# A change to a kernel

A Trainium2 kernel in Tile. Each change is traced through the code before it is run; then its result is given, and at the end why.

## The inputs

From the reference program:

~~~python
D_MODEL = 1024
BATCH = 1
SEQ = 256
DEPTH = 4
N_MIXERS = 3
RET_HEADS = 4
RET_DK = D_MODEL // RET_HEADS
RET_DV = 2 * RET_DK
RET_CHUNK = 128
GN_EPS = 1e-5
LRU_WIDTH = (5 * D_MODEL) // 4
LRU_BLOCKS = 10
LRU_BLOCK_DIM = LRU_WIDTH // LRU_BLOCKS
CONV_WIDTH = 4
LRU_C = 8.0
MLA_HEADS = 8
MLA_NOPE = 128
MLA_ROPE = 64
MLA_V = 128
MLA_Q_RANK = 384
MLA_KV_RANK = 256
ATTN_BLOCK = 128
D_FF = 4 * D_MODEL
ROPE_BASE = 10000.0
LN_EPS = 1e-5
RMS_EPS = 1e-6
ALPHA = (2.0 * DEPTH) ** 0.25
BETA = (8.0 * DEPTH) ** -0.25
N_RET = (DEPTH + 2) // 3
N_LRU = (DEPTH + 1) // 3
N_MLA = DEPTH // 3
DEPTH_2 = 1
GRID_W = 64
DILATED_GROUPS = ((128, 1), (512, 4), (2048, 16))
N_GROUPS_A = len(DILATED_GROUPS)
HEADS_PER_GROUP_A = 8
HEAD_DIM_A = 64
N_HEADS_A = N_GROUPS_A * HEADS_PER_GROUP_A
GROUP_WIDTH_A = HEADS_PER_GROUP_A * HEAD_DIM_A
A_QKV_WIDTH = 3 * N_HEADS_A * HEAD_DIM_A
BAND_BLK = 64
N_HEADS_B = 8
N_KV_B = 2
GQA_GROUP_B = N_HEADS_B // N_KV_B
HEAD_DIM_B = 128
def setup_inputs(seed=0):
    out = dict(first_inputs(seed))
    for name, value in second_inputs(seed + 1).items():
        if name != "x":
            out[name + "_2"] = value
    return out
def setup_inputs(seed=0):
    import zlib
    import numpy as np
    out = dict(_drawn_inputs(seed))
    spreads = {}
    factors = {'ret_gn_g': 8.0,
     'lru_conv_b': 8.0,
     'lru_b_a': 8.0,
     'lru_b_x': 8.0,
     'mla_q_norm': 8.0,
     'mla_kv_norm': 8.0,
     'mla_w_uq': 3.061,
     'mix_norm_2': 6.994,
     'b_gate_2': 8.0,
     'q_norm_2': 8.0,
     'k_norm_2': 8.0,
     'ffn2_norm_2': 2.87}
    for name, (base, spread) in spreads.items():
        noise = np.random.default_rng([zlib.crc32(name.encode()), seed]).standard_normal(out[name].shape)
        drawn = base * np.exp(spread * noise) if base else spread * noise
        out[name] = __import__('jax').numpy.asarray(drawn.astype(out[name].dtype))
    for name, factor in factors.items():
        out[name] = (out[name] * factor).astype(out[name].dtype)
    return out
~~~

## The kernel

This version passes the check below. Parts that the changes do not touch are left out, as marked.

~~~python
from contextlib import ExitStack
import numpy as np
import concourse.bass as bass
import concourse.tile as tile
from concourse import mybir
from concourse._compat import with_exitstack
F32 = mybir.dt.float32
F32R = mybir.dt.float32r
I32 = mybir.dt.int32
AF = mybir.ActivationFunctionType
ALU = mybir.AluOpType
AX = mybir.AxisListType
PSUM = bass.MemoryType.PSUM
DRAM = bass.MemoryType.DRAM
P = 128
S = 256
D = 1024
KD = D // P
ALPHA = 8.0 ** 0.25
LN_EPS = 1e-5
RMS_EPS = 1e-6
# ... lines 22 to 32 left out
TAIL = {("mlp", 0): 4, ("mlp", 1): 4, ("mlp", 2): 4, ("mlp", 3): 6, ("ffn", 1): 4, ("ffn", 2): 4}
# ... lines 34 to 49 left out
def _r(a, n):
    return list(range(a, a + n))
def _stream():
    out = []
    def add(seg, name, layer, r0, kk, runs):
        out.append((seg, name, layer, r0, kk, tuple(runs)))
    def mlp(i):
        seg = f"mlp{i}"
        nf = DFF // P
        for j in range(nf + MLP_LAG):
            if j < nf:
                add(seg, "mlp_w1", i, 0, KD, [(j * P, P)])
            if j >= MLP_LAG:
                add(seg, "mlp_w2", i, (j - MLP_LAG) * P, 1, [(0, D)])
    def ret(j):
        seg = f"ret{j}"
        def proj(h):
            for part in "vgqk" if h == 0 else "vqkg":
                if part in "vg":
                    for c in range(4):
                        add(seg, "ret_w_in", j, c * 256, 2, [(2048 * (1 + "vg".index(part)) + h * 512, 512)])
                else:
                    for c in range(2):
                        add(seg, "ret_w_in", j, 0, KD, [("qk".index(part) * 1024 + h * 256 + c * P, P)])
        def wo(h):
            for c in range(4):
                add(seg, "ret_w_o", j, (4 * h + c) * P, 1, [(0, D)])
# ... lines 77 to 81 left out
    def lru():
        for step, j in LRU_STEPS:
            j = int(j)
            for c in range(2):
                if step == "R":
                    add("lru", "lru_w_in", 0, 0, KD, [(1280 + (2 * j + c) * P, P)])
                elif step == "G":
                    add("lru", "lru_w_in", 0, 0, KD, [((2 * j + c) * P, P)])
                elif step == "W":
                    add("lru", "lru_w_o", 0, (2 * j + c) * P, 1, [(0, D)])
    def mla():
        for w, blocks in (((384, 320), (3, 3, 2)), ((0, 384), (2, 2, 2, 2))):
            for c, kk in enumerate(blocks):
                add("mla", "mla_w_in", 0, sum(blocks[:c]) * P, kk, [w])
        for u, n in MLA_STEPS:
# ... lines 97 to 99 left out
            elif u == "v":
                add("mla", "mla_w_ukv", 0, 0, 2, [(h * 256 + P, P) for h in _r(4 * n, 4)])
            elif u == "o":
                add("mla", "mla_w_o", 0, n * P, 1, [(0, D)])
            elif u in "qr":
# ... lines 105 to 110 left out
        for k in range(4, KD):
            add("mla", "mla_w_o", 0, k * P, 1, [(0, D)])
    def ffn(n):
        seg = f"ffn{n}"
        nf = DFF2 // P
        lag = FFN_LAG
        for j in range(nf + lag):
            if j < nf:
                add(seg, f"ffn{n}_w1_2", 0, 0, KD, [(j * P, P)])
                add(seg, f"ffn{n}_w3_2", 0, 0, KD, [(j * P, P)])
            if j >= lag:
                add(seg, f"ffn{n}_w2_2", 0, (j - lag) * P, 1, [(0, D)])
    def mix():
        o1 = 4608
        bproj = [(n, c) for n in MIX_B for c in range(4)]
        for n, c in bproj:
            add("mix", "w_in_2", 0, c * 256, 2, [(o1 + n * 512, 512)])
        for u, *k in MIX_STEPS:
            if u not in "qkvgAB" or k[0] in "ab":
                continue
            k = [int(c) for c in k]
            if u in "qk":
                p, g = k
                add("mix", "w_in_2", 0, 0, KD, [("qk".index(u) * 1536 + g * 512 + p * P, P)])
            elif u == "v":
                p, c = k
                add("mix", "w_in_2", 0, c * 256, 2,
                    [(3072 + g * 512 + p * P, P) for g in range(3)])
            elif u == "g":
                f, b = k
                add("mix", "w_in_2", 0, 0, KD, [(6144 + b * 1024 + f * P, P)])
            else:
                n = "ab"[u == "B"]
                add("mix", f"w_branch_{n}_2", 0, 0, 4 if u == "A" else 8, [(k[0] * P, P)])
        for k in range(KD):
            add("mix", "w_out_2", 0, k * P, 1, [(0, D)])
# ... lines 147 to 154 left out
    ffn(1)
    mix()
    ffn(2)
# ... lines 158 to 164 left out
WHOLE = {n for n, e in enumerate(STREAM) if e[1] == "lru_w_o" and e[3] // (2 * P) in LRU_WHOLE}
# ... lines 166 to 183 left out
def _consts():
    i = np.arange(P)
    c = {}
    c["ident"] = np.eye(P)
# ... lines 188 to 227 left out
def kernel_body(ctx, tc, d, out, dbg=None):
    nc = tc.nc
    ctx.enter_context(tc.manual_schedule())
    nv, ns, ng, nt = nc.vector, nc.scalar, nc.gpsimd, nc.tensor
    const = ctx.enter_context(tc.tile_pool(name="const", bufs=1))
    rawp = ctx.enter_context(tc.tile_pool(name="rawp", bufs=RAW_BUFS))
    hlp = ctx.enter_context(tc.tile_pool(name="hlp", bufs=HL_BUFS))
    xp = ctx.enter_context(tc.tile_pool(name="xp", bufs=2))
    xtp = ctx.enter_context(tc.tile_pool(name="xtp", bufs=1))
    gbp = ctx.enter_context(tc.tile_pool(name="gbp", bufs=1))
    sm = ctx.enter_context(tc.tile_pool(name="sm", bufs=4))
    accp = ctx.enter_context(tc.tile_pool(name="accp", bufs=1, space=PSUM))
    pp = ctx.enter_context(tc.tile_pool(name="pp", bufs=4, space=PSUM))
    drp = ctx.enter_context(tc.tile_pool(name="drp", bufs=1, space=DRAM))
    def stt(o, a, s, b, op0, op1):
        nv.scalar_tensor_tensor(out=o, in0=a, scalar=s, in1=b, op0=op0, op1=op1)
    def tt(o, a, b, op, eng=None):
# ... lines 245 to 252 stand in the diff
        nt.matmul(out=o, lhsT=a, rhs=b, start=start, stop=stop)
    MUL, ADD, SUB, MAX = ALU.mult, ALU.add, ALU.subtract, ALU.max
    def psb(name="pp"):
        return pp.tile([P, 512], F32, tag="pp", name=name)
    def split(src, h, l):
        ns.copy(out=h, in_=src)
        tt(l, src, h.bitcast(F32), SUB)
    seg_off = {}
    offs = []
    for e in STREAM:
        offs.append(seg_off.get(e[0], 0))
        seg_off[e[0]] = offs[-1] + P * _width(e)
    st = {"i": 0, "dma": 0, "split": 0, "base": 0, "pin": False, "raw": {}, "hl": {},
          "late": None, "soon": 0, "whole": [], "ahead": SPLIT_AHEAD, "then": []}
    NS = len(STREAM)
    def pump(i, n_dma=DMA_AHEAD):
        n_dma, n_split = min(i + n_dma, NS), min(i + st["ahead"], NS)
        n_split = min(n_split, st["base"] + HL_BUFS)
        while True:
# ... lines 272 to 275 left out
                t = rawp.tile([P, CMAX], F32, tag="raw", name="raw")
# ... lines 277 to 297 left out
            ns.copy(out=hl[:, 0, :c], in_=t[:, :c])
            low = (hl[:, 1, :c], t[:, :c], hl[:, 0, :c].bitcast(F32), SUB)
            if st["late"] is None or k < st["soon"]:
                tt(*low)
# ... lines 302 to 305 left out
    def then(f, *a):
        st["then"].append((f, a))
    def flush():
        old, st["then"] = st["then"], []
        for f, a in old:
            f(*a)
    def low_next(n):
        for _, low in (st["late"] or ())[:n]:
            tt(*low)
        if st["late"]:
            st["late"] = st["late"][n:]
    def low_parts(late, soon=0):
        st["soon"] = st["i"] + soon
        old, st["late"] = st["late"] or [], [] if late else None
        for k, low in old:
            if late and k >= st["soon"]:
                st["late"].append((k, low))
            else:
                tt(*low)
# ... lines 325 to 342 left out
    def ws(ps, ch, xT, kk, c0=0, first=True, last=True):
        h, l = ch
        for k in range(kk):
# ... lines 346 to 348 left out
            mm(ps, l[:, k, w], xT[:, k, 0, :], False, last and k == kk - 1)
    def ws2(bank, ch, xT, kk, c0=0):
# ... lines 351 to 355 left out
    def ws2_sum(bank, o):
        nv.tensor_reduce(out=o, in_=bank.rearrange("p (a n) -> p n a", a=2), axis=AX.X, op=ADD)
    def xs(ps, ch, xT, t, k0, kk, first, last, w0=0, w=None):
# ... lines 359 to 361 left out
        for k in range(kk):
            mm(ps, xT[:, k0 + k, 0, tok], h[:, k, w0:w1], first and k == 0, False)
            mm(ps, xT[:, k0 + k, 0, tok], l[:, k, w0:w1], False, False)
            mm(ps, xT[:, k0 + k, 1, tok], h[:, k, w0:w1], False, last and k == kk - 1)
    def xs_front(items, xT):
# ... lines 367 to 369 left out
        def part(t, c, passes):
            tok = slice(t * P, (t + 1) * P)
            _, k0, kk, outs, last = items[c]
            for k in range(kk):
                for ps, w0, w in outs[t]:
                    for x_, w_ in passes:
                        mm(ps, xT[:, k0 + k, x_, tok], chs[c][w_][:, k, w0:w0 + w],
                           k0 == k == x_ == w_ == 0, last and w_ == 1 and k + 1 == kk)
        for t in range(2):
            for c in range(len(chs)):
                part(t, c, ((0, 0), (1, 0)))
                if t == 0 and c >= len(chs) - 2:
                    yield
# ... lines 383 to 390 left out
    def acc_new():
        return [[accp.tile([P, 512], F32, tag=f"a{t}{n}", name=f"a{t}{n}") for n in range(2)]
                for t in range(2)]
    def down(acc, t, hid, ch, first, last, perm=False):
# ... lines 395 to 397 left out
        halves = [(acc[t][n], slice(n * 512, (n + 1) * 512)) for n in range(2)]
        for o, w in halves:
            mm(o, a, h[:, 0, w], first, False)
            mm(o, a, l[:, 0, w], False, False)
            mm(o, b, h[:, 0, w], False, last)
    def down_tail(acc, get_item, n_items, perm=False):
# ... lines 404 to 406 left out
        for t in range(2):
            tok = slice(t, S, 2) if perm else slice(t * P, (t + 1) * P)
            for n in range(2):
                w = slice(n * 512, (n + 1) * 512)
                for j, (hid, (h, l)) in enumerate(items):
                    if t == 1 and n == 1 and j >= n_items - 2:
# ... lines 413 to 415 left out
                        yield acc[t]
# ... lines 417 to 420 left out
            yield acc[t]
        pin(False)
    def front(names, xT, banks, done, stops=(2, 4)):
# ... lines 424 to 426 left out
        for g in range(2):
            for n, (ch, ps) in enumerate(out):
                for k in range(4 * g, 4 * g + 4):
                    mm(ps[:, 0:S], ch[0][:, k], xT[:, k, :, 0:P], k == 0, False)
                if g == 1 and n in stops:
                    yield
        low_next(2)
        for ch, ps in out:
            for k in range(4):
                mm(ps[:, S:2 * S], ch[0][:, k], xT[:, k, :, P:S], False, False)
        for n, (ch, ps) in enumerate(out):
# ... lines 438 to 452 left out
    def front_sum(ps, o):
        nv.tensor_reduce(out=o.rearrange("p (t n) -> p t n", t=2),
                         in_=ps.rearrange("p (t a n) -> p t n a", t=2, a=2), axis=AX.X, op=ADD)
    def front_banks():
        n = [0]
        def bank():
            n[0] += 1
            if n[0] > 2:
                return psb("fr")
            tag = f"a0{n[0] - 1}"
            return accp.tile([P, 512], F32, tag=tag, name=tag)
        return bank
    def new_x(t):
        return xp.tile([P, D], F32, tag=f"x{t}", name=f"x{t}")
    cs = {}
    def consts(pool, part, eng=nc.gpsimd):
        cs[part] = pool.tile([P, CARR[part].shape[1]], F32, name=f"cs{part}")
        eng.dma_start(out=cs[part], in_=d[f"consts{part}"])
# ... lines 471 to 473 left out
    idle = gbp.tile([P, D], F32, tag="gB", name="gB")[:, :S]
    nv.memset(idle, 0.0)
    x = [new_x(t) for t in range(2)]
# ... lines 477 to 483 left out
    def idle_mm(n):
        ps = accp.tile([P, 512], F32, tag="a11", name="a11")
# ... lines 486 to 489 left out
    ident = C("ident")
    mhalf = const.tile([P, 16], F32, name="mhalf")
    nv.memset(mhalf, -0.5)
    def rsqrt(o, v, mul, add):
        n = v.shape[-1]
        e = sm.tile([P, 16], F32, tag="ve", name="ve")
        ts2(e[:, :n], v, mul, add, MUL, ADD)
        tt(o, e[:, :n], mhalf[:, :n], ALU.pow, ng)
    def to_xT(xT, y, t, halves=(0, 1)):
        for g in halves:
            if t == 0:
                ps = psb("trp")
            else:
                ps = accp.tile([P, 512], F32, tag=f"a1{g}", name=f"a1{g}")
            ps = ps.rearrange("p (k n) -> p k n", k=4)
            for k in range(4):
                nt.transpose(ps[:, k], y[:, (4 * g + k) * P:(4 * g + k + 1) * P], ident)
# ... lines 507 to 509 left out
        return xtp.tile([P, KD, 2, S], F32R, tag="xT", name="xT")
    def rows(name, idx, pool, tag):
        g = pool.tile([P, D], F32, tag=tag, name=tag)
        nc.gpsimd.dma_start(out=g, in_=d[name][idx].partition_broadcast(P))
        return g
    halves = [slice(0, 512), slice(512, 1024)]
    def post_ln(x, acc_t, t, g, b):
        z = new_x(t)
        bs = sm.tile([P, 2, 6], F32, tag="bs", name="bs")
        for n, w in enumerate(halves):
            stt(z[:, w], x[:, w], ALPHA, acc_t[n], MUL, ADD)
            nv.bn_stats(out=bs[:, n], in_=z[:, w])
            if n == 0:
                yield
        mv = sm.tile([P, 2], F32, tag="mv", name="mv")
        nv.bn_aggr(out=mv, in_=bs)
        rs = sm.tile([P, 1], F32, tag="rs", name="rs")
        rsqrt(rs, mv[:, 1:2], 1.0, LN_EPS)
        for w in halves:
            stt(z[:, w], z[:, w], mv[:, 0:1], g[:, w], SUB, MUL)
            stt(z[:, w], z[:, w], rs, b[:, w], MUL, ADD)
        return z
    def residual(x, acc_t, t, c):
        z = new_x(t)
        for n, w in enumerate(halves):
            stt(z[:, w], acc_t[n], c, x[:, w], MUL, ADD)
# ... lines 536 to 541 stand in the diff
        for n, w in enumerate(halves):
            act(o[:, w], x[:, w], AF.Square, accum_out=ss[:, n:n + 1])
        tt(ss[:, 0:1], ss[:, 0:1], ss[:, 1:2], ADD)
        rs = sm.tile([P, 1], F32, tag="rs", name="rs")
        rsqrt(rs, ss[:, 0:1], 1.0 / D, RMS_EPS)
        for w in halves:
            stt(o[:, w], x[:, w], rs, g[:, w], MUL, MUL)
        return o
    tabs = ctx.enter_context(ExitStack())
    tabp = tabs.enter_context(tc.tile_pool(name="tabp", bufs=1, side="right"))
    trig = {}
    sins = tabp.tile([P, S], F32, name="sins")
    sp2 = tabp.tile([P, 10], F32, name="sp2")
    spn = tabp.tile([P, 10], F32, name="spn")
    hb = tabp.tile([P, 2, 10], F32, name="hb")
    C1 = 6.28125
    C2 = float(np.float32(np.float16(2 * np.pi - C1)))
# ... lines 559 to 565 left out
    def late_inputs():
# ... lines 567 to 570 left out
        nv.memset(rb[32:33], 1.0)
        nc.sync.dma_start(out=rb[0:32], in_=d["rel_bias_2"])
    def angles(k):
        if k == "r":
            nv.tensor_copy(out=pf, in_=pi_)
        ang = trg.tile([P, S], F32, name="ang")
        ts1(ang, pf, C("inv" + k), MUL)
# ... lines 578 to 583 left out
        for step in range(9):
            yield
            for n_, r_, sh, o in both:
                if step == 0:
                    ts2(n_, ang, float(1 / (2 * np.pi)), sh, MUL, ADD)
                elif step == 1:
                    ts1(n_, n_, MAGIC, ADD)
                elif step == 2:
                    ts1(n_, n_, -MAGIC, ADD)
                elif step < 6:
                    stt(r_, n_, -(C1, C2, C3)[step - 3], ang if step == 3 else r_, MUL, ADD)
                elif step == 6:
                    ts2(r_, r_, float(np.pi / 2) * (sh > 0), PI, ADD, ALU.min)
                elif step == 7:
                    ts1(r_, r_, -PI, MAX)
                else:
                    act(o, r_, AF.Sin)
        if k == "m":
            ts1(sins, trig["sinm"], C("sgn"), MUL)
    def gate_tables():
# ... lines 604 to 609 left out
        ts1(ab, lam, -1.0, MUL)
        tt(ab, ab, lam, MAX)
        act(ex, ab, AF.Exp, scale=-1.0)
        ts1(s_, ex, 2.0, ADD)
        nv.reciprocal(out=s_, in_=s_)
        tt(s_, s_, ex, MUL)
        tt(q_, s_, s_, MUL)
        nv.memset(po, 1.0 / 17)
        for n in (15, 13, 11, 9, 7, 5, 3, 1):
            tt(po, po, q_, MUL)
            ts1(po, po, 1.0 / n, ADD)
        tt(po, po, s_, MUL)
        ts2(ab, lam, -1.0, 0.0, MUL, MAX)
        ts1(po, po, 4.0, MUL)
        stt(sp2, ab, 2.0, po, MUL, ADD)
        ts1(spn, sp2, -2.0, MUL)
        ts1(hb[:, 0], V("lru_b_a", 0, 10), 0.5, MUL)
        ts1(hb[:, 1], V("lru_b_x", 0, 10), 0.5, MUL)
# ... lines 628 to 631 left out
    def tables():
        yield from angles("m")
        yield
        gate_tables()
        yield from bias_vectors()
# ... lines 637 to 641 left out
    def mlp(i, xT, perm=False, hook=None):
        nf = DFF // P
        tail = TAIL["mlp", i]
        with tc.tile_pool(name="mlpp", bufs=5) as mp:
            hid = {}
            def evac(j, r):
                h = mp.tile([P, 2, 2, S], F32R, tag="h", name="h")
                act(r, r, AF.Relu)
                act(r, r, AF.Square)
                ns.copy(out=h[:, :, 0], in_=r)
                then(tt, h[:, :, 1], r, h[:, :, 0].bitcast(F32), SUB)
                hid[j - 1], hid[j] = h[:, 0], h[:, 1]
            sums = {}
            def done(j, ps):
                if j % 2 == 0:
                    sums[0] = mp.tile([P, 2, S], F32, tag="su", name="su", bufs=3)
                front_sum(ps, sums[0][:, j % 2])
                if j % 2 == 1:
                    then(evac, j, sums[0])
            yield from front(["mlp_w1"] * FRONT, xT, front_banks(), done)
            acc = acc_new()
            for j in range(FRONT, nf + MLP_LAG):
                if hook:
                    hook(j)
                if j < nf:
                    ch = get("mlp_w1")
                    ps = psb()
                    ws2(ps, ch, xT, KD)
                    if j % 2 == 0:
                        su = mp.tile([P, 2, S], F32, tag="su", name="su", bufs=3)
                    ws2_sum(ps, su[:, j % 2])
                    if j % 2 == 1:
                        then(evac, j, su)
# ... lines 675 to 679 left out
            yield from down_tail(acc, lambda j: (hid[nf - tail + j], get("mlp_w2")), tail, perm)
    def ret(j, xT, hook=None):
        with tc.tile_pool(name="retp", bufs=2) as rp:
            hd = {}
            def rope(h, a, nm):
# ... lines 685 to 687 left out
                tt(o, a, cos[:, None, :].to_broadcast([P, 2, S]), MUL)
                for c, op in ((0, SUB), (1, ADD)):
                    tt(b, a[:, 1 - c], sin, MUL)
                    tt(o[:, c], o[:, c], b, op)
                hd[h, nm] = o
            def qk(h, nm, mid=None):
                a = rp.tile([P, 512], F32, tag="ra", name="ra")
                a = a.rearrange("p (c n) -> p c n", c=2)
                for c in range(2):
                    ps = psb()
# ... lines 698 to 701 left out
                then(rope, h, a, nm)
            def vg(h, nm, mid=None, ps=None, c0=0):
                ps = ps or [psb() for _ in range(2)]
# ... lines 705 to 716 left out
            def vg_out(h, nm, ps):
# ... lines 718 to 721 left out
                for t in range(2):
                    if nm == "v":
                        split(ps[t], o[:, t, 0], o[:, t, 1])
                    else:
                        act(o[:, t], ps[t], AF.Tanh, scale=0.5)
                        stt(o[:, t], o[:, t], 1.0, ps[t], ADD, MUL)
                hd[h, nm] = o
            def st_a(h):
                q, k = hd.pop((h, "q")), hd.pop((h, "k"))
                ps = psb()
# ... lines 732 to 736 left out
                tt(s_, ps[:, :384], C("dec", h * 384, 384), MUL)
# ... lines 738 to 740 left out
            def st_b(h):
                s_t, v = hd.pop((h, "s")), hd.pop((h, "v"))
                parts = []
                for t in range(2):
                    ps = psb()
# ... lines 746 to 749 left out
                    bs = sm.tile([P, 6], F32, tag="bs6", name="bs6")
                    mv = sm.tile([P, 2], F32, tag="mv", name="mv")
                    rs = sm.tile([P, 1], F32, tag="rs", name="rs")
                    nm = sm.tile([P, 1], F32, tag="nm", name="nm")
                    nv.bn_stats(out=bs, in_=ps)
                    nv.bn_aggr(out=mv, in_=bs)
                    rsqrt(rs, mv[:, 1:2], 4.0, 4.0 * LN_EPS)
                    parts.append((ps, mv, rs, nm))
                then(st_n, h, parts)
            def st_n(h, parts):
                y = rp.tile([P, 2, 512], F32, tag="y", name="y", bufs=1)
                for t, (ps, mv, rs, nm) in enumerate(parts):
# ... lines 762 to 764 left out
            def st_y(h):
                y, g = hd[h, "y"], hd.pop((h, "g"))
                for t in range(2):
                    tt(y[:, t], y[:, t], g[:, t], MUL)
            def st_c(h):
                y = hd.pop((h, "y"))
                yT = rp.tile([P, 4, 2, S], F32R, tag="yT", name="yT")
                for c2 in range(2):
                    ps = psb("trp")
                    for t in range(2):
                        for c in range(2):
                            nt.transpose(ps[:, c * S + t * P:c * S + t * P + P],
                                         y[:, t, (2 * c2 + c) * P:(2 * c2 + c + 1) * P], ident)
# ... lines 778 to 821 left out
    def lru(xT):
        with tc.tile_pool(name="lrup", bufs=2) as lp:
# ... lines 824 to 893 left out
            def done(n, ps):
# ... lines 895 to 897 left out
                front_sum(ps, gs[:, c] if j == 1 else xcs[j // 2][:, c])
                if c == j == 1:
                    gelu_a(0, gs)
            yield from front(["lru_w_in"] * 6, xT, front_banks(), done)
            acc = acc_new()
            for step, j in LRU_STEPS[3:-2]:
                j = int(j)
                pump(st["i"] + 2)
                if step in "RG":
                    ps = psb().rearrange("p (c n) -> p c n", c=2)
# ... lines 908 to 913 left out
                elif step == "W":
# ... lines 915 to 925 left out
                elif step == "V":
                    conv(j, xcs.pop(j))
                else:
                    {"C": step_c, "S": step_s, "D": step_d, "F": finish, "g": gelu_b}[step](j)
            yield from down_tail(acc, lambda j: (yTs[3 + j // 2][:, j % 2], get("lru_w_o")), 4)
    def mla(xT):
        scale = 192.0 ** -0.5
        with tc.tile_pool(name="mlap", bufs=2) as ap:
            pk, pq = ([psb() for _ in range(2)] for _ in range(2))
# ... lines 935 to 941 left out
            ssk, ssq = (sm.tile([P, 2], F32, tag="ss2", name="ss2") for _ in range(2))
            def square(t, ps, a, b, ss):
                act(cns[t][:, a:b], ps[t][:, :(b - a) * P], AF.Square, accum_out=ss[:, t:t + 1])
            def latents(ps, a, b, ss, g):
                w = (b - a) * P
                rs = sm.tile([P, 2], F32, tag="rs2", name="rs2")
                rsqrt(rs, ss, 1.0 / w, RMS_EPS)
# ... lines 949 to 951 left out
            def shared():
                for t in range(2):
                    pe = pk[t][:, 256:320]
                    a = cns[t][:, 3].rearrange("p (r n) -> p r n", r=2)
                    nv.tensor_copy(out=a, in_=pe[:, None, :].to_broadcast([P, 2, 64]))
                    b = cns[t][:, 6].rearrange("p (r n) -> p r n", r=2)
                    nv.tensor_copy(out=b[:, :, 0:32], in_=pe[:, None, 32:64].to_broadcast([P, 2, 32]))
                    nv.tensor_copy(out=b[:, :, 32:64], in_=pe[:, None, 0:32].to_broadcast([P, 2, 32]))
# ... lines 960 to 962 left out
            def latT(t, ps, cc, k, nk):
                tok = slice(t * P, (t + 1) * P)
                for n, c in enumerate(cc):
                    nt.transpose(ps[:, n * P:(n + 1) * P], cns[t][:, c], ident)
                split(ps[:, :nk * P].rearrange("p (k n) -> p k n", k=nk),
                      cT[:, k:k + nk, 0, tok], cT[:, k:k + nk, 1, tok])
                if k == 3:
                    tt(kr[:, tok], ps[:, 256:384], trig["cosm"][:, tok], MUL)
                    tt(kb[:, tok], ps[:, 384:512], sins[:, tok], MUL)
                    tt(kr[:, tok], kr[:, tok], kb[:, tok], ADD)
# ... lines 973 to 977 left out
            def part(chs, ps, w, t, passes, stops=()):
                tok = slice(t * P, (t + 1) * P)
                for c, (ch, k0, kk) in enumerate(chs):
# ... lines 981 to 987 left out
                    if c in stops:
                        yield
# ... lines 990 to 995 left out
            yield from part(*q_, 0, high, (2, 3))
# ... lines 997 to 1011 left out
            for t in range(2):
                latT(t, accp.tile([P, 512], F32, tag=f"a0{t}", name=f"a0{t}"), (4, 5, 3, 6), 3, 2)
# ... lines 1014 to 1022 left out
            def unit(u, n):
                if u == "k":
                    kn = ap.tile([P, 4, S], F32, tag="kn", name="kn")
                    ch = get("mla_w_ukv")
                    for g in range(2):
                        ps = psb()
                        for c in range(2):
                            ws(ps[:, c * S:(c + 1) * S], ch, kvT, 2, (2 * g + c) * P)
                        ns.copy(out=kn[:, 2 * g:2 * g + 2], in_=ps)
                    for h in range(4):
                        hd[4 * n + h, "kn"] = kn[:, h]
                elif u == "v":
                    v = ap.tile([P, 2, 512], F32, tag="v", name="v")
                    ch = get("mla_w_ukv")
                    for t in range(2):
                        ps = psb()
                        xs(ps, ch, kvT, t, 0, 2, True, True)
                        ns.copy(out=v[:, t], in_=ps)
                    for h in range(4):
                        hd[4 * n + h, "v"] = v[:, :, h * P:(h + 1) * P]
                elif u == "q":
                    ch = get("mla_w_uq")
                    ps = psb()
# ... lines 1046 to 1048 left out
                    ns.copy(out=qn, in_=ps)
                    for c in range(2):
                        hd[2 * n + c, "qn"] = qn[:, c]
                elif u == "r":
                    ch = get("mla_w_uq")
                    ps = psb()
                    ws(ps[:, :S], ch, qT, 3)
                    qr = ap.tile([P, S], F32, tag="qr", name="qr")
                    ns.copy(out=qr, in_=ps[:, :S])
                    hd["r", n] = ps, qr
                else:
# ... lines 1060 to 1062 left out
                    tt(qb, ps[:, S:], sins, MUL)
                    tt(qr, qr, trig["cosm"], MUL)
                    for c in range(2):
                        r = slice(64 * c, 64 * c + 64)
                        o = qz[2 * (n % 2) + c]
                        tt(o[r], qr[r], qb[r], ADD)
                        hd[2 * n + c, "qr"] = o
            def st_s(h):
                qn, qr, kn = hd.pop((h, "qn")), hd.pop((h, "qr")), hd.pop((h, "kn"))
                ps = psb()
# ... lines 1073 to 1077 left out
                tt(s_, ps[:, :384], C("cmask"), ADD)
                mx = sm.tile([P, 2], F32, tag="mx", name="mx")
                nv.tensor_reduce(out=mx[:, 0:1], in_=s_[:, 0:P], axis=AX.X, op=MAX)
                nv.tensor_reduce(out=mx[:, 1:2], in_=s_[:, P:384], axis=AX.X, op=MAX)
                ts1(mx, mx, -scale, MUL)
                sums = sm.tile([P, 2], F32, tag="sums", name="sums")
                act(s_[:, 0:P], s_[:, 0:P], AF.Exp, scale=scale, bias=mx[:, 0:1],
                    accum_out=sums[:, 0:1])
                act(s_[:, P:384], s_[:, P:384], AF.Exp, scale=scale, bias=mx[:, 1:2],
                    accum_out=sums[:, 1:2])
                hd[h, "s"] = (s_, sums)
            def st_n(h):
                s_, sums = hd[h, "s"]
                nv.reciprocal(out=sums, in_=sums)
                ts1(s_[:, 0:P], s_[:, 0:P], sums[:, 0:1], MUL)
                ts1(s_[:, P:384], s_[:, P:384], sums[:, 1:2], MUL)
            def st_t(h):
                s_, _ = hd.pop((h, "s"))
                ps = psb("trp")
                for c in range(3):
                    nt.transpose(ps[:, c * P:(c + 1) * P], s_[:, c * P:(c + 1) * P], ident)
                pT = ap.tile([P, 384], F32, tag="pT", name="pT")
                ns.copy(out=pT, in_=ps[:, :384])
                hd[h, "pT"] = pT
            def st_v(h):
                pT, v = hd.pop((h, "pT")), hd.pop((h, "v"))
                ps = psb()
# ... lines 1105 to 1109 left out
            for u, n in MLA_STEPS:
                n = int(n)
                if u == "X":
                    for t in range(2):
                        latT(t, psb("trp"), (0, 1, 2), 0, 3)
                    fes.close()
                    fp = fes.enter_context(tc.tile_pool(name="mlaz", bufs=1, side="right"))
                    for c in range(4):
                        qz.append(fp.tile([P, S], F32, name=f"qz{c}"))
                        nv.memset(qz[c][64 * (1 - c % 2):64 * (2 - c % 2)], 0.0)
                elif u in "SNTV":
                    {"S": st_s, "N": st_n, "T": st_t, "V": st_v}[u](n)
                elif u == "o":
                    if not acc:
                        acc = acc_new()
                    ch = get("mla_w_o")
                    for t in range(2):
                        down(acc, t, oT[:, n], ch, n == 0, False)
                else:
# ... lines 1129 to 1143 stand in the diff
                h = mp.tile([P, 2, S], F32R, tag="h", name="h")
                stt(r, r, 1.0, a, ADD, MUL)
                tt(r, r, b, MUL)
                ns.copy(out=h[:, 0], in_=r)
                then(tt, h[:, 1], r, h[:, 0].bitcast(F32), SUB)
                hid[j] = h
# ... lines 1150 to 1170 stand in the diff
                if c < nf - tail:
                    ch = get(w[2])
                    for t in range(2):
                        down(acc, t, hid[c], ch, c == 0, False)
            yield from down_tail(acc, lambda j: (hid[nf - tail + j], get(w[2])), tail)
    bd = drp.tile([4, 8, 256], F32, name="bd")
    def bias_vectors():
        with tc.tile_pool(name="bvp", bufs=1, side="right") as bp:
            bv = bp.tile([8, 1024], F32, name="bv")
            for n, g in enumerate((0, 0, 1, 2)):
                yield
                ps = psb()
                mm(ps[:8, :256], rb[:, g * 8:g * 8 + 8], hot[:, n * 256:(n + 1) * 256], True, True)
                ns.copy(out=bv[:, n * 256:(n + 1) * 256], in_=ps[:8, :256])
                nc.gpsimd.dma_start(out=bd[n], in_=bv[:, n * 256:(n + 1) * 256])
    def mix(xT, bd):
        with ExitStack() as es:
            mp = es.enter_context(tc.tile_pool(name="mixp", bufs=1))
            oTB = mp.tile([P, 8, 2, S], F32R, name="oTB")
            oTA = mp.tile([P, 4, 2, S], F32R, name="oTA")
# ... lines 1191 to 1199 left out
            for n, nm in enumerate(("q_norm_2", "k_norm_2")):
# ... lines 1201 to 1204 left out
                tt(rt[:, n, 0], ca, gb[:, None, :].to_broadcast([P, 2, P]), MUL)
                for a in range(2):
                    tt(rt[:, n, 1, :, a::2], sa[:, :, a::2],
# ... lines 1208 to 1212 left out
            def nrope_in(pss, w):
                parts = []
                for ps in pss:
                    q = wp.tile([P, 512], F32, tag="bq", name="bq", bufs=4)
                    r = wp.tile([P, 512], F32, tag="pe", name="br", bufs=4)
                    ns.copy(out=q[:, :w], in_=ps[:, :w])
                    act(r[:, :w], ps[:, :w], AF.Square)
                    parts.append((q, r))
                return parts
            def nrope(parts, nh, n):
                w = nh * P
                rss = []
                for q, r in parts:
                    ss = sm.tile([P, 4], F32, tag="ss4", name="ss4")
                    rs = sm.tile([P, 4], F32, tag="rs4", name="rs4")
                    nv.tensor_reduce(out=ss[:, :nh], axis=AX.X, op=ADD,
                                     in_=r[:, :w].rearrange("p (h n) -> p h n", h=nh))
                    rsqrt(rs[:, :nh], ss[:, :nh], 1.0 / P, RMS_EPS)
                    rss.append(rs)
                for t, (q, r) in enumerate(parts):
                    qv, rv = (o[:, :w].rearrange("p (h n) -> p h n", h=nh) for o in (q, r))
                    tt(qv, qv, rss[t][:, :nh, None].to_broadcast([P, nh, P]), MUL)
                    for a in range(2):
                        tt(rv[:, :, a::2], qv[:, :, 1 - a::2],
                           rt[:, n, 1, t, None, a::2].to_broadcast([P, nh, 64]), MUL)
                    tt(qv, qv, rt[:, n, 0, t, None, :].to_broadcast([P, nh, P]), MUL)
                    tt(q[:, :w], q[:, :w], r[:, :w], ADD)
# ... lines 1240 to 1243 left out
            def bproj_in(n, ps):
                if n == 2:
                    for t in range(2):
                        ns.copy(out=vB[:, t], in_=ps[t][:, 256:512])
                return nrope_in(ps, 512 if n < 2 else 256)
            def btr(n, t):
                nh = 4 if n < 2 else 2
                o = hd["bo", n][t][0]
                pt = psb("trp")
                for h in range(nh):
                    nt.transpose(pt[:, h * P:(h + 1) * P], o[:, h * P:(h + 1) * P], ident)
                dst = qT[:, 4 * n:4 * n + 4] if n < 2 else kT
                ns.copy(out=dst[:, :, t * P:(t + 1) * P],
                        in_=pt[:, :nh * P].rearrange("p (h n) -> p h n", h=nh))
            nb = [0]
            def side_bank():
                tag = ("a00", "a01", "a10")[nb[0] % 3]
                nb[0] += 1
                return accp.tile([P, 512], F32, tag=tag, name=tag)
            def b_s(h):
# ... lines 1264 to 1267 left out
                mx = sm.tile([P, 2], F32, tag="mx", name="mx")
                nv.tensor_reduce(out=mx, in_=ps.rearrange("p (t n) -> p t n", t=2), axis=AX.X,
                                 op=MAX)
                ts1(mx, mx, -scB, MUL)
                e = wp.tile([P, 512], F32, tag="pe", name="pe", bufs=4)
                su = sm.tile([P, 2], F32, tag="sums", name="sums")
                for t in range(2):
                    w = slice(t * S, (t + 1) * S)
                    act(e[:, w], ps[:, w], AF.Exp, scale=scB, bias=mx[:, t:t + 1],
                        accum_out=su[:, t:t + 1])
                hd["e", "b", h] = (e, su)
            def b_n(h):
                e, su = hd["e", "b", h]
                nv.reciprocal(out=su, in_=su)
                for t in range(2):
                    w = slice(t * S, (t + 1) * S)
                    ts1(e[:, w], e[:, w], su[:, t:t + 1], MUL)
            def b_t(h):
                e, su = hd.pop(("e", "b", h))
                pt = side_bank()
                for t in range(2):
                    for j in range(2):
                        nt.transpose(pt[:, j * S + t * P:j * S + (t + 1) * P],
                                     e[:, t * S + j * P:t * S + (j + 1) * P], ident)
                pT = wp.tile([P, 512], F32, tag="pT", name="pT")
                ns.copy(out=pT, in_=pt)
# ... lines 1294 to 1302 left out
            def bias_rows(p):
                tb = wp.tile([P, 2, 5, P], F32, tag="tb", name="tb")
                for n, (a, sh) in enumerate(((1, 0), (2, 0), (3, 0), (0, 0), (1, 1))):
                    b0 = bd[a, 2 * p, sh:sh + 1]
# ... lines 1307 to 1311 left out
            def aproj_qk(p, g, c):
# ... lines 1313 to 1315 left out
                ps = psb()
# ... lines 1317 to 1320 left out
                else:
                    ns.copy(out=qk[:, c, g], in_=ps[:, :S])
            def aproj_v(p, c):
                if c == 0:
                    hd["v"] = [psb() for _ in range(2)]
# ... lines 1326 to 1329 left out
                if c == 3:
                    for t in range(2):
                        ns.copy(out=hd["a", p][2][:, t], in_=ps[t][:, :384])
            order = {0: ((1, 0), (2, 0), (0, 0), (0, 1)), 1: ((0, 0), (1, 1), (2, 1), (0, 1))}
            def a_s(p, t):
# ... lines 1335 to 1337 left out
                for n, (g, kt) in enumerate(order[t]):
# ... lines 1339 to 1343 left out
                for hh in range(2):
                    e = wp.tile([P, 512], F32, tag="pe", name="pe", bufs=4)
                    tab = tb[:, hh].rearrange("p a n -> p (a n)")[:, (1 - t) * P:(5 - t) * P]
                    tt(e, pss[hh], tab, ADD)
                    mx = sm.tile([P, 1], F32, tag="mx1", name="mx1")
                    nv.tensor_reduce(out=mx, in_=e, axis=AX.X, op=MAX, negate=True)
                    su = sm.tile([P, 1], F32, tag="sums1", name="sums1")
                    act(e, e, AF.Exp, bias=mx, accum_out=su)
                    out.append((e, su))
                hd["e", "a", p, t] = out
            def a_n(*k):
                for e, su in hd[("e", "a") + k]:
                    nv.reciprocal(out=su, in_=su)
                    ts1(e, e, su, MUL)
            def a_t(*k):
                out = []
                for e, su in hd.pop(("e", "a") + k):
                    pt = side_bank()
                    for n in range(4):
                        nt.transpose(pt[:, n * P:(n + 1) * P], e[:, n * P:(n + 1) * P], ident)
                    pT = wp.tile([P, 512], F32, tag="pT", name="pT")
                    ns.copy(out=pT.rearrange("p (a n) -> p a n", a=4)[:, :, ::-1],
# ... lines 1366 to 1368 left out
            def a_v(p, t):
                pTs = hd.pop(("p", "a", p, t))
                v = hd["a", p][2]
                if t == 0:
                    hd["ao", p] = accp.tile([P, 512], F32, tag="a11", name="ao")
                po = hd["ao", p]
                tok = slice(t * P, (t + 1) * P)
                for n, (g, kt) in enumerate(order[t]):
# ... lines 1377 to 1383 left out
            ps = {n: [psb() for _ in range(2)] for n in (0, 2)}
            yield from xs_front([("w_in_2", 2 * (n % 4), 2, [[(b, 0, 512)] for b in
# ... lines 1386 to 1389 left out
            for u, *k in MIX_STEPS:
# ... lines 1391 to 1397 left out
                elif u == "j":
                    if n == 0:
                        ps[1] = [psb() for _ in range(2)]
                    bproj(1, n, ps[1])
                elif u == "I":
                    hd["in", n] = bproj_in(n, ps.pop(n))
                elif u == "R":
                    hd["bo", n] = hd.pop(("in", n))
                    nrope(hd["bo", n], 4 if n < 2 else 2, n // 2)
                elif u == "X":
                    for t in range(2):
                        btr(n, t)
                elif u in "qk":
                    aproj_qk(n, k[0], "qk".index(u))
                elif u == "v":
                    aproj_v(n, k[0])
                elif u == "g":
                    if th is None:
# ... lines 1416 to 1419 left out
                        ts1(hbg, V("b_gate_2", 0, 16), 0.5, MUL)
                    b = k[0]
                    if b == 0:
                        ps["g"] = psb().rearrange("p (c n) -> p c n", c=2)
# ... lines 1424 to 1427 left out
                else:
                    if ("m", n) not in ps:
                        ps["m", n] = psb().rearrange("p (c n) -> p c n", c=2)
# ... lines 1431 to 1444 left out
                    stt(a, th[:, n], 1.0, pm[:, 0], ADD, MUL)
                    stt(b, th[:, 8 + n], 1.0, pm[:, 1], ADD, MUL)
                    tt(a, a, b, ADD)
# ... lines 1448 to 1453 left out
            yield from down_tail(acc, lambda c: (m[:, 4 + c], get("w_out_2")), 4)
# ... lines 1455 to 1458 left out
    def boundary(prev, fin, nxt):
        def rest(f):
            while True:
                try:
                    next(f)
                except StopIteration as e:
                    return e.value
        f = fin(0, next(prev))
        next(f)
        low_next(1)
        y0 = rest(f)
        xT = new_xT()
        f = fin(1, next(prev))
        next(f)
        to_xT(xT, y0, 0, (0,))
        next(prev)
        to_xT(xT, y0, 0, (1,))
        next(prev)
        next(prev, None)
        g = nxt(xT)
        next(g)
        y1 = rest(f)
        to_xT(xT, y1, 1, (0,))
        next(g)
        to_xT(xT, y1, 1, (1,))
        return g
    def ln(i, n):
        if (i, n) > (0, 0):
            g, b = rows("ln_g", (i, n), gbp, "gB"), rows("ln_b", (i, n), tabp, "bB")
        def fin(t, a):
            g_, b_ = (g, b) if (i, n) > (0, 0) else first_rows
# ... lines 1490 to 1505 stand in the diff
    first_rows = []
    def opening(nm, a, ch=None):
        if ch and nm == "v":
            for x_, w_ in ((0, 0), (1, 0), (0, 1)):
                for k in range(2):
                    mm(a[0], xT0[:, k, x_, 0:P], ch[w_][:, k], x_ == w_ == k == 0, False)
            to_xT(xT0, x[1], 1)
            st["ahead"] = SPLIT_AHEAD
            pump(st["i"])
        elif ch:
            xs(a[0], ch, xT0, 0, 0, 2, True, False)
        elif (nm, a) == ("v", 1):
            late_inputs()
        elif nm == "g":
            for _ in range(3):
                next(ang, None)
        elif (nm, a) == ("h", 1):
            first_rows.extend((rows("ln_g", (0, 0), gbp, "gB"), rows("ln_b", (0, 0), tabp, "bB")))
    order = [lambda xT: ret(0, xT, opening), lambda xT: mlp(0, xT, hook=early), lru, lambda xT: mlp(1, xT), mla,
             lambda xT: mlp(2, xT), lambda xT: ret(1, xT), lambda xT: mlp(3, xT, True)]
    st["ahead"] = 1
    pump(0)
    g = order[0](xT0)
    for i in range(7):
        g = boundary(g, ln(i // 2, i % 2), order[i + 1])
        tap("mf"[i % 2] + str(i // 2))
    xd = drp.tile([S, D], F32, name="xd")
    for t in range(2):
        nc.gpsimd.dma_start(out=xd[t * P:(t + 1) * P, :], in_=x[t])
# ... lines 1535 to 1544 stand in the diff
    gf = rows("final_norm_2", (), gbp, "gB")
    for t in range(2):
        a = next(g)
        y = new_x(t)
        ss = sm.tile([P, 2], F32, tag="ss", name="ss")
        for n, w in enumerate(halves):
            stt(x[t][:, w], a[n], 0.25, x[t][:, w], MUL, ADD)
            act(a[n], x[t][:, w], AF.Square, accum_out=ss[:, n:n + 1])
            tt(y[:, w], x[t][:, w], gf[:, w], MUL)
            if t == 1 and n == 0:
                next(g)
                next(g)
        tt(ss[:, 0:1], ss[:, 0:1], ss[:, 1:2], ADD)
        rs = sm.tile([P, 1], F32, tag="rs", name="rs")
        rsqrt(rs, ss[:, 0:1], 1.0 / D, RMS_EPS)
        ts1(y[:, halves[0]], y[:, halves[0]], rs, MUL)
        act(y[:, halves[1]], y[:, halves[1]], AF.Copy, scale=rs)
        for w in halves:
# ... lines 1563 to 1568 left out
def pack(inputs):
    w = {s: [] for s in SEGS}
    src = {}
    for seg, name, layer, r0, kk, runs in STREAM:
# ... lines 1573 to 1579 left out
        w[seg].append(a.reshape(kk, P, -1).transpose(1, 0, 2).reshape(-1))
# ... lines 1581 to 1586 left out
    out["x"] = np.asarray(inputs["x"]).reshape(S, D)
    out["positions"] = np.asarray(inputs["positions"]).reshape(S)
    for n in ("ln_g", "ln_b", "ffn1_norm_2", "mix_norm_2", "ffn2_norm_2", "final_norm_2",
# ... lines 1590 to 1595 left out
def kernel(**inputs):
    import concourse.bacc as _bacc
    from concourse.bass_utils import run_bass_kernel_spmd as _run
# ... lines 1599 to 1605 left out
    out = nc.dram_tensor("out_0_dram", (S, D), F32, kind="ExternalOutput").ap()
# ... lines 1607 to 1609 left out
    return r.results[0]["out_0_dram"].reshape(1, S, D)
~~~

## The check

Each version is built for the chip and then run in the instruction-level simulator with its race detector on. The run must end, and the outputs must be finite and agree with the reference within bounds. A version can fail by a data race, a semaphore race, a deadlock, NaN or inf, wrong values, a read of memory that it has not written, or a refusal by the build. The simulator fills memory that was never written with NaN and refuses most reads of bytes that still belong to an earlier tile. Tile gives a tile its slot at its first write; tiles of one tag take their slots in the order in which the code first writes them, while other ready work may be reordered; a deadlock over slots is found when the kernel is built. The race detector takes semaphore waits and drains, with what follows from them, as order. Queue order serves between TensorE's matmuls and transposes, except in the row-tile case below; on another engine it does not order a compute instruction's write after an earlier compute instruction's read, whatever the distance. It also counts as data races, when nothing orders them, two engines on one PSUM bank and 32-partition quadrant, reads included; two matmuls from different row tiles of one tiling mode into one bank and quadrant; and two Pool instructions in which different Q7 cores both read or both write the same 16 partitions, the cores being counted from each operand's start partition. A wait on an engine's compute instruction covers its earlier compute instructions. Most reads of SBUF or PSUM bytes last written under another tensor's name are refused, padding included.

## Change 1, to the kernel above

~~~diff
--- before.py
+++ after.py
@@ -245,8 +245,8 @@
         (eng or nv).tensor_tensor(out=o, in0=a, in1=b, op=op)
     def ts2(o, a, s1, s2, op0, op1):
         nv.tensor_scalar(out=o, in0=a, scalar1=s1, scalar2=s2, op0=op0, op1=op1)
-    def ts1(o, a, s1, op0):
-        nv.tensor_scalar(out=o, in0=a, scalar1=s1, scalar2=None, op0=op0)
+    def ts1(o, a, s1, op0, eng=None):
+        (eng or nv).tensor_scalar(out=o, in0=a, scalar1=s1, scalar2=None, op0=op0)
     def act(o, i, f, **kw):
         ns.activation(out=o, in_=i, func=f, **kw)
     def mm(o, a, b, start, stop):
@@ -536,6 +536,21 @@
             if n == 0:
                 yield
         return z
+    def gain_rows(x, g, t, rms):
+        o = new_x(t)
+        for w in halves:
+            tt(o[:, w], x[:, w], g[:, w], MUL)
+        rms[t], rms["q", t] = mhalf[:, 12 + t:13 + t], mhalf[:, 14 + t:15 + t]
+        def factor():
+            sq = accp.tile([P, 512], F32, tag="a11", name="sq")
+            ss = sm.tile([P, 2], F32, tag="ss", name="ss")
+            for n, w in enumerate(halves):
+                act(sq, x[:, w], AF.Square, accum_out=ss[:, n:n + 1])
+            tt(ss[:, 0:1], ss[:, 0:1], ss[:, 1:2], ADD)
+            rsqrt(rms[t], ss[:, 0:1], 1.0 / D, RMS_EPS)
+            ts1(rms["q", t], rms[t], 0.25, MUL, ng)
+        rms["f", t] = factor
+        return o
     def rms_rows(x, g, t):
         o = new_x(t)
         ss = sm.tile([P, 2], F32, tag="ss", name="ss")
@@ -1129,15 +1144,31 @@
                     unit(u, n)
             yield from down_tail(acc, lambda c: (oT[:, 4 + c], get("mla_w_o")), 4)
             fes.close()
-    def ffn(seg, xT):
+    def ffn(seg, xT, rms=None):
         nf = DFF2 // P
         lag = FFN_LAG
         w = [f"ffn{seg}_w{k}_2" for k in (1, 3, 2)]
         tail = TAIL["ffn", seg]
         with tc.tile_pool(name="ffnp", bufs=8) as mp:
             hid = {}
+            if rms:
+                fac = mp.tile([P, S], F32, name="fac", bufs=1)
+                one = mp.tile([P, P], F32, name="one", bufs=1)
+                nv.memset(one, 1.0)
+            def diagonals():
+                for t in range(2):
+                    rms["d", t] = mp.tile([P, P], F32, name=f"dg{t}", bufs=1)
+                    ts1(rms["d", t], ident, rms[t], MUL)
+            def factors():
+                ps = psb()
+                for t in range(2):
+                    mm(ps[:, t * P:(t + 1) * P], one, rms["d", t], True, True)
+                ns.copy(out=fac, in_=ps[:, :S])
+            def scaled(j, a, b):
+                tt(a, a, fac, MUL)
+                then(evac, j, a, b)
             def evac(j, a, b):
-                r = mp.tile([P, S], F32, tag="r", name="r", bufs=2)
+                r = mp.tile([P, S], F32, tag="r", name="r", bufs=4)
                 act(r, a, AF.Tanh, scale=0.5)
                 then(evac_on, j, r, a, b)
             def evac_on(j, r, a, b):
@@ -1150,21 +1181,31 @@
             sums = {}
             def done(n, ps):
                 if n % 2 == 0:
-                    sums[0] = mp.tile([P, 2, S], F32, tag="su", name="su", bufs=3)
-                front_sum(ps, sums[0][:, n % 2])
-                if n % 2 == 1:
-                    then(evac, n // 2, sums[0][:, 0], sums[0][:, 1])
+                    sums[n // 2] = mp.tile([P, 2, S], F32, tag="su", name="su", bufs=4)
+                su = sums[n // 2]
+                front_sum(ps, su[:, n % 2])
+                if rms and n == 0:
+                    for t in range(2):
+                        rms["f", t]()
+                elif rms and n == 2:
+                    diagonals()
+                elif rms and n == 4:
+                    factors()
+                    for j in range(2):
+                        then(scaled, j, sums[j][:, 0], sums[j][:, 1])
+                elif n % 2 == 1 and not (rms and n < 4):
+                    then(scaled if rms else evac, n // 2, su[:, 0], su[:, 1])
             yield from front([w[k % 2] for k in range(FRONT)], xT, front_banks(), done,
                              (4, 5) if seg == 1 else (3, 4))
             acc = acc_new()
             for j in range(FRONT // 2, nf + lag):
                 if j < nf:
-                    su = mp.tile([P, 2, S], F32, tag="su", name="su", bufs=3)
+                    su = mp.tile([P, 2, S], F32, tag="su", name="su", bufs=4)
                     for n in range(2):
                         ps = psb()
                         ws2(ps, get(w[n]), xT, KD)
                         ws2_sum(ps, su[:, n])
-                    then(evac, j, su[:, 0], su[:, 1])
+                    then(scaled if rms else evac, j, su[:, 0], su[:, 1])
                 c = j - lag
                 if c < 0:
                     continue
@@ -1490,16 +1531,16 @@
             x[t] = yield from post_ln(x[t], a, t, g_, b_)
             return x[t]
         return fin
-    def ln_rms(i, n, name):
+    def ln_gain(i, n, name, rms):
         last = ln(i, n)
         g = rows(name, (0,), tabp, "gC")
         def fin(t, a):
-            return rms_rows((yield from last(t, a)), g, t)
+            return gain_rows((yield from last(t, a)), g, t, rms)
         return fin
     def rms(name, c):
         g = rows(name, (0,), gbp, "gB")
         def fin(t, a):
-            x[t] = yield from residual(x[t], a, t, c)
+            x[t] = yield from residual(x[t], a, t, c[t] if isinstance(c, list) else c)
             return rms_rows(x[t], g, t)
         return fin
     ang = angles("r")
@@ -1535,10 +1576,11 @@
     for t in range(2):
         x[t] = new_x(t)
         nc.gpsimd.dma_start(out=x[t], in_=xd[t:S:2, :])
-    g = boundary(g, ln_rms(3, 1, "ffn1_norm_2"), lambda xT: ffn(1, xT))
+    later = {}
+    g = boundary(g, ln_gain(3, 1, "ffn1_norm_2", later), lambda xT: ffn(1, xT, later))
     tap("f3")
     tabs.close()
-    g = boundary(g, rms("mix_norm_2", 0.25), lambda xT: mix(xT, bd))
+    g = boundary(g, rms("mix_norm_2", [later["q", t] for t in range(2)]), lambda xT: mix(xT, bd))
     tap("ffn1")
     g = boundary(g, rms("ffn2_norm_2", 0.5), lambda xT: ffn(2, xT))
     tap("mix")
~~~

### Trace

1. The hunks, in order.
   - `ts1` gains `eng=None`.
   - `gain_rows` is new: a `new_x(t)` tile, `mhalf` columns 12+t and 14+t, PSUM tag `a11` as `sq`, `sm` tag `ss`.
   - `ffn` gains `rms`. New tiles in `ffnp` are `fac`, `one`, `dg0` and `dg1`. New functions are `diagonals`, `factors` (one `pp` bank) and `scaled`. `r` goes to 4 buffers.
   - `done` keeps `sums` by j, `su` goes to 4 buffers, and `scaled` comes before `evac`.
   - `ln_rms` becomes `ln_gain`, and `rms` accepts a list for `c`.
   - The call sites use the dict `later`.

2. `ts1(rms["q", t], rms[t], 0.25, MUL, ng)` is the only use of the new argument. It is a Pool `tensor_scalar` with all operands in SBUF, [128,1] fp32, starting at partition 0. The Trainium skill (GPSIMD Engine Reference) denies Pool PSUM. Each Q7 core reads the partitions it wrote itself in the pow just before. This is legal.

3. Does storing results in `mhalf` spoil the -0.5 exponents? `rsqrt` reads `mhalf[:, :n]`, and the printed callers have n of 1, 2 or 4. The writes go to columns 12 to 15. `nv.memset(mhalf, -0.5)` covers the tile earlier. The pow that writes column 12 reads column 0, so input and output do not overlap. No printed reader reaches column 12 as an exponent.

4. Are the keys present when used? `boundary` runs `y0 = rest(f)`, which reaches `gain_rows` for t=0, before `g = nxt(xT)` and `next(g)`. The dict is therefore non-empty when the body of `ffn` evaluates `if rms:`. `y1 = rest(f)` fills t=1 between the two yields of `front`. The printed structure of `front` puts both yields before its final loop, whose end is left out and which must produce the `done` calls. The list `[later["q", t] ...]` is built after the boundary returns, with both keys set.

5. x tiles: each tag has two slots. `post_ln` writes z beside the old x, and `gain_rows` writes o in the slot the old x frees. `factor` later reads z, which `x[t]` keeps until `residual`. `residual` takes o's slot, whose last readers are the transposes. z is therefore live under its own name when `factor` reads it. The `gC` rows are read only inside `fin`, before `tabs.close()`; `factor` does not touch them.

6. PSUM bank `a11`: `to_xT(xT, y1, 1, (1,))` uses it last, and it precedes `done(0)`. `factor` writes `sq` twice for each t with fp32 ACTIVATE outputs, which ScalarE may write to PSUM. Nothing reads `sq`. `acc_new()` follows the front, so its `a11` comes after both `sq` tiles. Tile orders slot reuse, and the earlier users are already traced, so no cycle forms.

7. The front: six chunks, n = 0..5. `front_banks` gives `a00` and `a01`, then four `pp` banks to n = 2, 3, 4, 5, which is all of `pp`. At n=4 `factors` calls `psb()`. Could it wait for ever? The oldest `pp` slot belongs to n=2, read by `front_sum` in `done(2)`, traced earlier. The slot frees and j=3 continues with later ones.

8. By hand through `done`:
   - n=0 allocates sums[0] and runs both factors.
   - n=1 only sums.
   - n=2 allocates sums[1] and runs `diagonals`; columns 12 and 13 are already written by Pool.
   - n=3 only sums, because `n < 4`.
   - n=4 allocates sums[2], runs `factors`, and queues `scaled` for 0 and 1.
   - n=5 queues `scaled` for 2.
   
   Every j is queued once, and `fac` is written before any `scaled`.

9. The matmul: `one` is [128,128] of ones and `dg t` is diag(r). The output is sum over k of diag[k, n] = r_n on all partitions, columns t*128..t*128+127. The second `start=True` clears bits and not data, as the PSUM page of the Trainium skill states, and no partial sum is open. The copy reads 256 columns, all written. K and M are 128, so there is one row tile.

10. Values: o = x*g, so both projections lack the per-token r. `scaled` restores it on a, giving tanh(0.5*r*a0) and the linear factor r*a0. b keeps b0. The hidden value is the right one divided by r, and `down` is linear in it. `residual` then uses c = 0.25*r per row in place of 0.25. Columns of `fac` follow `tok = t*P..`, matching the t-then-n order of `front_sum` and the rows of `x[t]`. The permuted loading affects both alike. r uses sum of squares /1024 plus RMS_EPS over the ungained x, as `rms_rows` did.

11. `stt(z[:, w], acc_t[n], c, x[:, w], MUL, ADD)` with c a [128,1] fp32 SBUF column is a legal pointer scalar. One tensor input is in PSUM and one in SBUF, and all start at partition 0.

12. Slot cycles: sums 0, 1 and 2 take three `su` slots and j=3 the fourth. j=4 needs evac_on(0) traced. The calls of `flush` are left out. With one flush per `get`, j=3's two gets run scaled and evac for 0..2 (three `r` slots of four), and j=4's first get runs evac_on before `ws2_sum` writes `su`. The slots suffice under that count.

13. Does the extra stage reach past the tail? The last j is queued before `down_tail`, whose tail is 4. The chain is scaled, evac, evac_on, low part: four flushes against four gets, with `hid[nf-1]` looked up after three. FFN_LAG and the flush sites are left out, so the margin is not decidable further. Nothing printed breaks it.

14. `ffn(2)` passes no dict: `done` queues `evac` at n = 1, 3 and 5 as before. `if rms and n == 0` is false, so no factor code runs.

15. Space: `ffnp` grows by 1 KiB for `fac`, 1.5 KiB for `one` and the diagonals, 2 KiB for `su` and 2 KiB for `r`, to about 30.5 KiB from printed tiles. `mlpp` takes 26 KiB. The total cannot be formed.

16. Weighing: no printed line shows a fault. The riskiest new access is the late read of `rms["q", t]` and `fac`. It closes by `factor` and `factors` being traced in `done(0)` and `done(4)`, before `scaled` and `residual`. The remaining doubt is the longer deferred chain against the unseen lag. The forecast is a pass.

Verdict before the run: it passes the check (chance of passing: 79 in 100).

### Result

The version passed the check. It also gave the right result on a Trainium2 chip.

## Why change 1 passed

A near version deadlocked:

~~~text
DeadlockException: Deadlock detected!
Tile raw_11940 (needed by I-11941, InstDMACopy from kernel.py::278) is waiting for a slot of tag 'raw' (without tag= or offset=, a tile's tag is its name) of pool 'rawp' (bufs=6); all of that tag's slots are held by raw_11749, raw_11793, raw_11821, raw_11855, raw_11885, raw_11912.
Tile r_11834 (needed by I-11835, InstActivation from kernel.py::251) is waiting for a slot of tag 'r' (without tag= or offset=, a tile's tag is its name) of pool 'ffnp' (bufs=2); all of that tag's slots are held by r_11798, r_11800.
If the tiles on a line above must be live at the same time, raise bufs= for their tag or give some of them another tag.
[cut]
~~~

From that version to this one:

~~~diff
--- before.py
+++ after.py
@@ -1169,5 +1169,5 @@
                 then(evac, j, a, b)
             def evac(j, a, b):
-                r = mp.tile([P, S], F32, tag="r", name="r", bufs=2)
+                r = mp.tile([P, S], F32, tag="r", name="r", bufs=4)
                 act(r, a, AF.Tanh, scale=0.5)
                 then(evac_on, j, r, a, b)
~~~

The tight place is the `r` tag. In the front, `done` holds back the first two jobs and queues both at `n == 4`: `for j in range(2): then(scaled, j, ...)`. So `evac` for 0 and 1 later runs in one flush and takes two `r` slots. `evac_on` does not end their life, because it queues `then(tt, h[:, 1], r, ...)`, which reads `r` one flush later. If `evac` of the next job comes before that read, it needs a third slot. `r = mp.tile([P, S], F32, tag="r", name="r", bufs=4)` supplies it.

With `bufs=2` the build stopped. `r_11834` waits, and the slots are held by `r_11798` and `r_11800`, whose close ids are likely the pair 0 and 1. The activation that needs `r_11834` probably stands before the deferred `tt` calls that would free them, and VectorE probably reaches those only behind a low-part `tt` of `pump` whose `ns.copy` is queued on ScalarE behind that activation, so the traced order cannot advance. The wait on `raw_11940` is likely a consequence. That a slot stays held until its tile's last reader is not stated by the message, but it fits the two slots that the message lists as held. The flush sites are left out, so the exact interleaving is inferred.

The trace in hindsight. The forecast was right. Step 12 decided the slot question, but its timing is off. It says "j=3's two gets run scaled and evac for 0..2 (three `r` slots of four)"; the near version's message puts two `r` tiles 2 ids apart and the waiting one 34 ids after the second, so likely 0 and 1 ran together and 2 apart. Its peak of at least three is right. It did not say that the deferred `tt` holds `r` past `evac_on`, though step 13 lists that low part. Steps 7, 12 and 13 rested on left-out flush, front and lag lines; the pass settles the slots, the lag margin of step 13 and the space doubt of step 15. The chip run also gave the right result.

To carry over. When a change queues several deferred jobs at once instead of one at a time, follow each tile through every deferred stage to its last reader, and count how many of its tag are live when the next one is first written.
